# A change to a kernel

A Trainium2 kernel in Tile. Each change is traced through the code before it is run; then its result is given, and at the end why.

## The inputs

From the reference program:

~~~python
D_MODEL = 1024
BATCH = 1
SEQ = 1024
DEPTH = 2
CTX_LEN = 256
GRID_W = 64
N_MIXERS = 3
MIXER_POOL = 0
MIXER_ATTN = 1
MIXER_RET = 2
POOL_WINDOWS = (2, 4, 8, 16)
POOL_GROUP = D_MODEL // 4
ATTN_HEADS = 8
ATTN_KV_HEADS = 2
ATTN_HEAD_DIM = D_MODEL // ATTN_HEADS
ATTN_GROUP = ATTN_HEADS // ATTN_KV_HEADS
Q_BLOCK = 128
ROPE_THETA = 10000.0
RET_HEADS = 4
RET_DK = D_MODEL // RET_HEADS
RET_DV = 2 * D_MODEL // RET_HEADS
RET_CHUNK = 128
D_FF = 2816
CONV_WIDTH = 3
EPS = 1e-6
kernel_name = 'hybrid_pool_gqa_retention_convffn_dit'
_drawn_inputs = setup_inputs
def setup_inputs(seed: int = 0) -> dict:
    key = jax.random.key(seed)
    ks = jax.random.split(key, 22)
    n_pool, n_attn, n_ret = _layer_counts()
    d = D_MODEL
    def nrm(k, shape):
        return jax.random.normal(k, shape, jnp.float32)
    def w(k, shape, fan_in, gain=1.0):
        return nrm(k, shape) * (gain * fan_in ** -0.5)
    def ones_noise(k, shape):
        return 1.0 + 0.05 * nrm(k, shape)
    decay_base = jnp.asarray(np.log(2.0 ** (5 + np.arange(RET_HEADS)) - 1.0).astype(np.float32))
    return {
        'x': nrm(ks[0], (BATCH, SEQ, d)),
        'c': nrm(ks[1], (BATCH, d)),
        'ctx': nrm(ks[2], (BATCH, CTX_LEN, d)),
        'c_ctx': nrm(ks[3], (d,)),
        'ada_w': w(ks[4], (DEPTH, d, 6 * d), d, 0.5),
        'ada_b': 0.01 * nrm(ks[5], (DEPTH, 6 * d)),
        'norm_w': ones_noise(ks[6], (DEPTH, 2, d)),
        'pool_w': w(ks[7], (n_pool, 4, POOL_GROUP, POOL_GROUP), POOL_GROUP),
        'pool_b': 0.01 * nrm(ks[8], (n_pool, d)),
        'pool_scale': ones_noise(ks[9], (n_pool, d)),
        'attn_w_qkv': w(ks[10], (n_attn, d, (ATTN_HEADS + 2 * ATTN_KV_HEADS) * ATTN_HEAD_DIM), d),
        'attn_q_gain': ones_noise(ks[11], (n_attn, ATTN_HEAD_DIM)),
        'attn_k_gain': ones_noise(ks[12], (n_attn, ATTN_HEAD_DIM)),
        'attn_w_o': w(ks[13], (n_attn, ATTN_HEADS * ATTN_HEAD_DIM, d), ATTN_HEADS * ATTN_HEAD_DIM),
        'ret_w_in': w(ks[14], (n_ret, d, 2 * RET_HEADS * RET_DK + 2 * RET_HEADS * RET_DV), d),
        'ret_decay_logit': decay_base[None, None, :] + 0.1 * nrm(ks[15], (n_ret, 2, RET_HEADS)),
        'ret_gn_w': ones_noise(ks[16], (n_ret, RET_HEADS * RET_DV)),
        'ret_w_out': w(ks[17], (n_ret, RET_HEADS * RET_DV, d), RET_HEADS * RET_DV),
        'ffn_w_up': w(ks[18], (DEPTH, d, 2 * D_FF), d),
        'ffn_conv_w': w(ks[19], (DEPTH, CONV_WIDTH, 2 * D_FF), CONV_WIDTH),
        'ffn_conv_b': 0.01 * nrm(ks[20], (DEPTH, 2 * D_FF)),
        'ffn_w_down': w(ks[21], (DEPTH, D_FF, d), D_FF),
    }
def setup_inputs(seed=0):
    import zlib
    import numpy as np
    out = dict(_drawn_inputs(seed))
    spreads = {}
    factors = {'ctx': 8.0,
     'c_ctx': 3.441,
     'ada_b': 3.839,
     'pool_b': 8.0,
     'pool_scale': 3.914,
     'attn_q_gain': 8.0,
     'attn_k_gain': 8.0,
     'ffn_conv_b': 8.0}
    for name, (base, spread) in spreads.items():
        noise = np.random.default_rng([zlib.crc32(name.encode()), seed]).standard_normal(out[name].shape)
        drawn = base * np.exp(spread * noise) if base else spread * noise
        out[name] = __import__('jax').numpy.asarray(drawn.astype(out[name].dtype))
    for name, factor in factors.items():
        out[name] = (out[name] * factor).astype(out[name].dtype)
    return out
~~~

## The kernel

This version passes the check below. Parts that the changes do not touch are left out, as marked.

~~~python
from contextlib import ExitStack
import numpy as np
import concourse.bass as bass
import concourse.tile as tile
from concourse import mybir
from concourse.masks import make_identity
from concourse._compat import with_exitstack
F32 = mybir.dt.float32
F32R = mybir.dt.float32r
AF = mybir.ActivationFunctionType
ALU = mybir.AluOpType
AX = mybir.AxisListType
PSUM = bass.MemoryType.PSUM
DRAM = bass.MemoryType.DRAM
P = 128
D = 1024
KT = D // P
LAT = 1024
CTX = 256
TOK = LAT + CTX
NT = TOK // P
NLT = LAT // P
DFF = 2816
NJ = DFF // P
HEADS = 8
KVH = 2
HD = 128
EPS = 1e-6
GRID_W = 64
ROPE_THETA = 10000.0
WINDOWS = (2, 4, 8, 16)
SEGS = ((0, LAT), (LAT, CTX))
HEAP = 216
TM = 176
CH0 = ((0, 512), (512, 512), (1024, 256))
BAND = sum(P + w - 1 for w in WINDOWS)
BOFF = [sum(P + v - 1 for v in WINDOWS[:g]) for g in range(4)]
EOFF = [sum(v // 2 for v in WINDOWS[:g]) for g in range(4)]
EOFF += [sum(v // 2 for v in WINDOWS) + sum(v // 2 - 1 for v in WINDOWS[:g]) for g in range(4)]
EDGE = sum(v - 1 for v in WINDOWS)
CH1 = ((0, 512), (512, 512))
def _rope_table():
    pos = np.arange(LAT)
    axis = HD // 2
    inv = np.float32(ROPE_THETA) ** (-np.arange(0, axis, 2, dtype=np.float32) / np.float32(axis))
    row = (pos // GRID_W).astype(np.float32)[:, None] * inv
    col = (pos % GRID_W).astype(np.float32)[:, None] * inv
    t = np.concatenate([np.cos(row), np.cos(col), np.sin(row), np.sin(col)], axis=1)
    return np.ascontiguousarray(t.astype(np.float32))
def _band_table():
# ... lines 51 to 55 left out
        def block(q, count):
            inside = (p >= q - h) & (p < q + h)
            return inside * (np.float32(1) / count.astype(np.float32)) - (p == q).astype(np.float32)
# ... lines 59 to 66 left out
def backbone(ctx: ExitStack, tc: tile.TileContext, io, out: bass.AP, dbg=None):
# ... lines 68 to 71 left out
    dram = ctx.enter_context(tc.tile_pool(name="dram", bufs=1, space=DRAM))
    x2_d = dram.tile([LAT, D], F32, name="x2_d")
    row_d = dram.tile([4, D], F32, name="row_d")
    nc.alloc_sbuf_tensor("arena", [P, HEAP * 256], F32)
    arena0 = nc.sbuf_base - HEAP * 1024
    cp = ctx.enter_context(tc.tile_pool(name="const", bufs=1))
    pp = ctx.enter_context(tc.tile_pool(name="psum", bufs=1, space=PSUM))
    ident = cp.tile([P, P], F32, name="ident")
    ones = cp.tile([P, 2, 32], F32, name="ones")
    c_t = cp.tile([P, KT, 32], F32, name="c_t")
    cols = cp.tile([P, 160], F32, name="cols")
    conv = [cp.tile([P, 4, 2 * NJ], F32, name=f"conv{l}") for l in range(2)]
    gain = cp.tile([P, 2, HD], F32, name="gain")
    mod = cp.tile([P, 2, 6, 2, KT], F32, name="mod")
    mixa = cp.tile([P, 2, KT], F32, name="mixa")
    mixb = cp.tile([P, 2, KT], F32, name="mixb")
    st = cp.tile([P, 4, 16], F32, name="st")
    hs = cp.tile([P, 4, 4, 8], F32, name="hs")
    stt = cp.tile([P, 8, 4], F32, name="stt")
    placed = {}
    psum = pp.tile([P, 8 * 512], F32, name="psum")
    def at(kb, *shape, r=False):
        n, o = int(np.prod(shape)), int(round(kb * 1024))
        key = o, n, r
        if key not in placed:
            placed[key] = nc.alloc_sbuf_tensor_at(
                f"a{o}_{n}{'r' if r else ''}", [P, n], F32R if r else F32, offset=arena0 + o).ap()
        v = placed[key]
        if len(shape) == 2:
            v = v.rearrange("p (a b) -> p a b", b=shape[1])
        elif len(shape) == 3:
            v = v.rearrange("p (a b c) -> p a b c", b=shape[1], c=shape[2])
        return v
    class Ring:
        def __init__(self, items):
            self.items, self.n = list(items), 0
        def __call__(self):
            self.n += 1
            return self.items[(self.n - 1) % len(self.items)]
    def bank(b):
        return psum[:, b * 512 : (b + 1) * 512]
    tm_lat, tm_ctx = at(TM, NLT, D), at(TM + 4 * NLT, NT - NLT, D)
    def tm(i, *cut):
        v = tm_lat[:, i] if i < NLT else tm_ctx[:, i - NLT]
        return v[:, cut[0] : cut[1]] if cut else v
    def tm_pair(i):
        return tm_lat[:, i : i + 2] if i < NLT else tm_ctx
    make_identity(nc, ident)
    nc.gpsimd.memset(ones, 0.0)
    for s in range(2):
        nc.gpsimd.memset(ones[:, s, s : s + 1], 1.0)
    nc.gpsimd.memset(c_t, 0.0)
    def split(hi, lo, src, lo_eng=None):
        nc.scalar.copy(hi, src)
        (lo_eng or nc.gpsimd).tensor_tensor(out=lo, in0=src, in1=hi.bitcast(F32), op=ALU.subtract)
    def mm3(ps, lh, ll, rh, rl, first, last):
        nc.tensor.matmul(ps, lh, rh, start=first, stop=False)
        nc.tensor.matmul(ps, lh, rl, start=False, stop=False)
        nc.tensor.matmul(ps, ll, rh, start=False, stop=last)
    def rstd_a(ss, n_mean, m, r):
        nc.vector.tensor_scalar(out=m, in0=ss, scalar1=1.0 / n_mean, scalar2=EPS, op0=ALU.mult, op1=ALU.add)
        nc.scalar.activation(r, m, AF.Sqrt)
    def rstd_b(m, r, t):
        nc.vector.reciprocal(r, r)
        nc.vector.scalar_tensor_tensor(out=t, in0=m, scalar=-0.5, in1=r, op0=ALU.mult, op1=ALU.mult)
        nc.vector.tensor_tensor(out=t, in0=t, in1=r, op=ALU.mult)
        nc.vector.scalar_tensor_tensor(out=r, in0=t, scalar=1.5, in1=r, op0=ALU.add, op1=ALU.mult)
    def rstd_from(ss, n_mean, m, r, t):
        rstd_a(ss, n_mean, m, r)
        rstd_b(m, r, t)
    todo = []
    def on(t, *fns):
        for fn in fns:
            todo.append((t, len(todo), fn))
    raw = Ring(at(160 + 4 * q, D) for q in range(4))
    dts = [(at(10 * k, TOK, r=True), at(10 * k + 5, TOK, r=True)) for k in range(KT)]
    pwl = [(at(o, 4, 2, 256, r=True), at(o + 8, 4, 2, 256, r=True)) for o in (88, 120)]
    pwr = at(144, 4, 2, 256)
    bands = [at(112 + 2.125 * v, BAND) for v in range(3)]
    scaled = [at(112 + 2.125 * (3 + i), BAND) for i in range(NT)]
    edges = at(139.75, EDGE)
    zero = at(152, 512, r=True)[0:1]
    ones_t, stage, rcc, r0 = (at(156 + 0.5 * q, P) for q in range(4))
    r1, rc = at(152, P), [at(152.5 + 0.5 * q, P) for q in range(4)]
    arow0, shrow = Ring(at(158 + q, 256) for q in range(2)), at(154.5, 256)
    mixrow = [at(80 + 4 * s, D) for s in range(2)]
    brow = [at(144 + 4 * s, D) for s in range(2)]
    xh2 = [at(o, D) for o in (104, 108, 112, 116, 96, 100, 136, 140, 148, 132)]
    ys = Ring(at(o, D) for o in (140, 136))
    one = Ring(bank(b) for b in range(7))
    nc.gpsimd.memset(ones_t, 1.0)
    for i in range(NT):
        src = x_in[i * P : (i + 1) * P] if i < NLT else ctx_in[(i - NLT) * P : (i - NLT + 1) * P]
# ... lines 165 to 170 left out
            nc.sync.dma_start(rcc[8:16], io["c_ctx"].rearrange("(k p) -> k p", p=P))
    def rows_load():
        nc.sync.dma_start(r0[0:48], ada_b_rows(io, 0))
        nc.sync.dma_start(r0[48:80], io["norm_w"].rearrange("l s (k p) -> (l s k) p", p=P))
        nc.sync.dma_start(r0[80:88], io["pool_b"].rearrange("l (k p) -> (l k) p", p=P))
        nc.sync.dma_start(r0[88:96], io["pool_scale"].rearrange("l (k p) -> (l k) p", p=P))
    def rows_load2():
        nc.sync.dma_start(r1[0:48], ada_b_rows(io, 1))
        for l in range(2):
            nc.sync.dma_start(rc[2 * l][0:88], io["ffn_conv_w"][l, 0:2].rearrange("t (k p) -> (t k) p", p=P))
            nc.sync.dma_start(rc[2 * l + 1][0:44], io["ffn_conv_w"][l, 2].rearrange("(k p) -> k p", p=P))
            nc.sync.dma_start(rc[2 * l + 1][44:88], io["ffn_conv_b"][l].rearrange("(k p) -> k p", p=P))
        nc.sync.dma_start(gain[:, 0], io["attn_q_gain"].partition_broadcast(P).rearrange("p a b -> p (a b)"))
        nc.sync.dma_start(gain[:, 1], io["attn_k_gain"].partition_broadcast(P).rearrange("p a b -> p (a b)"))
    loads, loaded, used = [], {}, set()
    units0 = (1, 2, 0, 4, 3, 5)
    tenant = {}
    def queue(key, kb, fn):
        loads.append((tenant.get(kb), fn))
        tenant[kb] = key
    def pump(key=None):
        used.add(key)
        while loads and loads[0][0] in used:
            loads.pop(0)[1]()
    def queue_ada(n, kb):
        def fn():
            u, k = units0[n // KT], n % KT
            loaded[n] = at(kb, D)
            nc.sync.dma_start(loaded[n], ada_w[0, k * P : (k + 1) * P, u * D : (u + 1) * D])
        queue(n, kb, fn)
    def pw_in():
        for g in range(4):
            nc.sync.dma_start(pwr[:, g], io["pool_w"][0, g].rearrange("(k p) c -> p k c", p=P))
    adab = [cols[:, 16:64], cols[:, 112:160]]
    normw = cols[:, 64:96].rearrange("p (l s k) -> p l s k", l=2, s=2)
    poolb = cols[:, 96:104]
    poolscale = cols[:, 104:112]
    def rows_in(src, a, b):
        pt, n = one(), b - a
        nc.tensor.transpose(pt[:, 0:n], src[0:n], ident[0:n, 0:n])
        nc.vector.tensor_copy(cols[:, a:b], pt[:, 0:n])
    def silu_c():
        nc.scalar.activation(c_t[:, :, 0], cols[:, 0:8], AF.Silu)
        nc.scalar.activation(c_t[:, :, 1], cols[:, 8:16], AF.Silu)
    def rows_in2():
        pt = bank(6)
        nc.tensor.transpose(pt[:, 0:48], r1[0:48], ident[0:48, 0:48])
        nc.vector.tensor_copy(cols[:, 112:160], pt[:, 0:48])
        for l in range(2):
            pt = bank(6)
            nc.tensor.transpose(pt[:, 0:88], rc[2 * l][0:88], ident[0:88, 0:88])
            nc.tensor.transpose(pt[:, 88:176], rc[2 * l + 1][0:88], ident[0:88, 0:88])
            nc.vector.tensor_copy(conv[l], pt[:, 0:176].rearrange("p (t k) -> p t k", t=4))
    def to_row(src, n, r, ps, stg):
        nc.tensor.transpose(ps[0 : n * KT, 0:P], src, ident)
        nc.vector.tensor_copy(stg[0 : n * KT], ps[0 : n * KT, 0:P])
        nc.sync.dma_start(row_d[r : r + n].rearrange("s (k p) -> (s k) p", p=P), stg[0 : n * KT])
    def row_in(dst, r):
        nc.sync.dma_start(dst, row_d[r : r + 1].partition_broadcast(P).rearrange("p a b -> p (a b)"))
    def ada_mm(n):
        wt, k, ps = loaded.pop(n), n % KT, bank(7)[:, 0:256]
        for j in range(4):
            nc.tensor.matmul(
                ps[32 * j : 32 * j + 32], c_t[:, k, :], wt[:, j * 256 : (j + 1) * 256],
                start=k == 0, stop=k == KT - 1, tile_position=(0, 32 * j))
        pump(n)
    def turned_rows(row, pt):
        for b in range(2):
            nc.tensor.transpose(pt[:, b * P : (b + 1) * P], row[:, b * P : (b + 1) * P], ident)
        return pt[:, 0:256].rearrange("p (b j r) -> p b j r", b=2, j=4)
    def ada_row():
        row = arow0()
        nc.vector.tensor_copy(row, bank(7)[:, 0:256])
        arows.append(row)
    arows = []
    def ada_turn(u, pt):
        ptv = turned_rows(arows.pop(), pt)
        bias = adab[0][:, u * 8 : u * 8 + 8].rearrange("p (j b) -> p b j", b=2)
        for s in range(2):
            nc.vector.tensor_tensor(
                out=mod[:, 0, u, s].rearrange("p (j b) -> p b j", b=2), in0=ptv[:, :, :, s], in1=bias, op=ALU.add)
    def scale_cols(l, sub, streams):
        for s in range(streams):
            m = mod[:, l, 3 * sub + 1, s]
            nc.vector.scalar_tensor_tensor(
                out=m, in0=m, scalar=1.0, in1=normw[:, l, sub], op0=ALU.add, op1=ALU.mult)
    ss, mm_, rs, tt_ = (st[:, q, 0:NT] for q in range(4))
    def square(i, out_, on_act):
        if on_act:
            nc.scalar.activation(out_, tm(i), AF.Square, accum_out=ss[:, i : i + 1])
        else:
            nc.vector.scalar_tensor_tensor(
                out=out_, in0=tm(i), scalar=1.0, in1=tm(i), op0=ALU.mult, op1=ALU.mult, accum_out=ss[:, i : i + 1])
    def rstd_of(a, b):
        rstd_from(ss[:, a:b], D, mm_[:, a:b], rs[:, a:b], tt_[:, a:b])
    def make_bands():
        nc.gpsimd.memset(ys.items[0][0:1], 0.0)
        nc.scalar.copy(zero, ys.items[0][0:1, 0:512])
        o = 0
        for v in (1, 2):
            nc.gpsimd.tensor_copy(bands[v], bands[0])
            for g, w in enumerate(WINDOWS):
                n = w // 2 if v == 1 else w // 2 - 1
                q = BOFF[g] + (w // 2 - 1 if v == 1 else P)
                if n:
                    nc.gpsimd.tensor_copy(bands[v][:, q : q + n], edges[:, o : o + n])
                o += n
    def scale_band(i):
        v = 1 if i in (0, NLT) else 2 if i in (NLT - 1, NT - 1) else 0
        nc.vector.tensor_scalar(out=scaled[i], in0=bands[v], scalar1=rs[:, i : i + 1], scalar2=1.0,
                                op0=ALU.mult, op1=ALU.mult)
    def window(kt, o, n):
        g = kt // 2
        w = WINDOWS[g]
        so, sn = next((a, m) for a, m in SEGS if a <= o < a + m)
        tiles = list(range(o // P, (o + n) // P))
        tiles += [i for i in (tiles[0] - 1, tiles[-1] + 1) if so <= i * P < so + sn]
        parts = []
        for i in tiles:
            first = i * P - w // 2 + 1
            a, b = max(first, o), min(i * P + P + w // 2, o + n)
            if a < b:
                parts.append((i, a, b, BOFF[g] - first))
        ps = one()
        nc.tensor.matmul(ps[:, 0:n], zero[:, 0:P], zero[:, 0:n], start=True, stop=False)
        for q, (i, a, b, sh) in enumerate(parts):
            nc.tensor.matmul(ps[:, a - o : b - o], tm(i, kt * P, (kt + 1) * P), scaled[i][:, a + sh : b + sh],
                             start=False, stop=q == len(parts) - 1)
        hi, lo = (d[:, o : o + n] for d in dts[kt])
        split(hi, lo, ps[:, 0:n], nc.vector)
    def fold_scale(s, kt):
        g, b = divmod(kt, 2)
        hi, lo, a = pwl[s][0][:, g, b], pwl[s][1][:, g, b], mod[:, 0, 1, s, kt : kt + 1]
        nc.scalar.activation(hi, pwr[:, g, b], AF.Copy, scale=a)
        nc.vector.scalar_tensor_tensor(out=lo, in0=pwr[:, g, b], scalar=a, in1=hi.bitcast(F32),
                                       op0=ALU.mult, op1=ALU.subtract)
    pairs = Ring(psum[:, q * D : (q + 1) * D] for q in range(2))
    def mix_cols():
        for s in range(2):
            nc.vector.tensor_tensor(out=mixa[:, s], in0=mod[:, 0, 2, s], in1=poolscale, op=ALU.mult)
    def mix(i):
        s = int(i >= NLT)
        ps = pairs()
        for g in range(4):
            for b in range(2):
                hi, lo = (d[:, i * P : (i + 1) * P] for d in dts[2 * g + b])
                mm3(ps[:, g * 256 : (g + 1) * 256], hi, lo, pwl[s][0][:, g, b], pwl[s][1][:, g, b], b == 0, b == 1)
        mixps[i] = ps
    mixps = {}
    def mix_out(i, eng):
        y = ys()
        nc.vector.tensor_tensor(out=y, in0=mixps.pop(i), in1=mixrow[int(i >= NLT)], op=ALU.mult)
        eng.tensor_tensor(out=tm(i), in0=tm(i), in1=y, op=ALU.add)
    zs = at(152, KT, 32)
    def shift_a():
        nc.gpsimd.memset(zs, 0.0)
        for s in range(2):
            sh = mod[:, 0, 0, s]
            for g, w in enumerate(WINDOWS):
                k2 = slice(2 * g, 2 * g + 2)
                nc.vector.tensor_scalar(out=zs[:, k2, s], in0=sh[:, k2], scalar1=float(w), scalar2=1.0 / w,
                                        op0=ALU.mult, op1=ALU.mult)
            nc.vector.tensor_tensor(out=zs[:, :, s], in0=zs[:, :, s], in1=sh, op=ALU.subtract)
    def shift_b(ps):
        for b in range(2):
            for g in range(4):
                nc.tensor.matmul(ps[32 * g : 32 * g + 32, 0:256], zs[:, 2 * g + b], pwr[:, g, b],
                                 start=b == 0, stop=b == 1, tile_position=(0, 32 * g))
        nc.vector.tensor_copy(shrow, ps[:, 0:256])
    def shift_c(ps):
        ptv = turned_rows(shrow, ps)
        for s in range(2):
            m = mixb[:, s].rearrange("p (g b) -> p b g", b=2)
            nc.vector.tensor_tensor(out=m, in0=ptv[:, :, :, s], in1=poolb.rearrange("p (g b) -> p b g", b=2), op=ALU.add)
            nc.vector.tensor_tensor(out=mixb[:, s], in0=mixb[:, s], in1=mixa[:, s], op=ALU.mult)
    def add_bias(i, eng):
        eng.tensor_tensor(out=tm(i), in0=tm(i), in1=brow[int(i >= NLT)], op=ALU.add)
    def square2(i):
        square(i, xh2[i], True)
    def norm2(i):
        nc.vector.tensor_scalar(out=xh2[i], in0=tm(i), scalar1=rs[:, i : i + 1], scalar2=None, op0=ALU.mult)
    def arrive(n):
        return 20.9 + 1.46 * n + 3 * (n > KT)
    raw_kb = (160, 164, 168, 172)
    tenant.update({kb: "windows" for kb in (112, 116)})
    slots = 2 * (raw_kb + (80, 84, 104, 108)) + 2 * (raw_kb + (104, 108, 112, 116)) + 2 * raw_kb
    for n in range(5 * KT):
        queue_ada(n, slots[n])
        if n == 7:
            queue("pw", None, pw_in)
    rows_load()
    on(8, lambda: rows_in(rcc, 0, 16), silu_c)
    on(9, make_bands)
    on(25, lambda: rows_in(r0, 16, 112))
    junk = Ring(at(64 + 4 * q, D) for q in range(4))
    for i in range(NT):
        on(5 + 1.46 * i, lambda i=i: square(i, junk(), i % 2 == 0))
    on(12.8, lambda: rstd_of(0, 5))
    on(20.5, lambda: rstd_of(5, NT))
    for i in range(NT):
        on(15 if i < 5 else 22.5, lambda i=i: scale_band(i))
    for kt in range(KT):
        on(15.8 + 1.4 * kt, lambda kt=kt: window(kt, 0, 512))
        on(28 + 1.8 * kt, lambda kt=kt: window(kt, 512, 512))
        on(42 + 0.8 * kt, lambda kt=kt: window(kt, LAT, CTX))
    on(49, lambda: pump("windows"))
    for n in range(5 * KT):
        on(arrive(n), lambda n=n: ada_mm(n))
    for q, u in enumerate(units0[:5]):
        t = arrive(KT * q + 7) + 0.1
        on(t, ada_row)
        on(t + 1.3, lambda u=u, q=q: ada_turn(u, bank(6)))
    on(arrive(7) + 1.5, lambda: scale_cols(0, 0, 2))
    for s in range(2):
        for kt in range(KT):
            on((33.5, 50)[s] + 0.4 * kt, lambda s=s, kt=kt: fold_scale(s, kt))
    t = arrive(15) + 1.5
    on(t, mix_cols, lambda: to_row(mixa, 2, 2, bank(6), stage), lambda: [row_in(mixrow[s], 2 + s) for s in range(2)])
    t = arrive(23) + 1.5
    on(t, shift_a)
    on(t + 2, lambda: shift_b(bank(6)))
    on(t + 4, lambda: shift_c(bank(6)))
    on(t + 6, lambda: to_row(mixb, 2, 0, bank(6), stage), lambda: [row_in(brow[s], s) for s in range(2)])
    on(t + 8, rows_load2)
    on(86, rows_in2)
    on(arrive(31) + 1.5, lambda: scale_cols(0, 1, 2))
    for n, i in enumerate((0, 1, 2, 3, 8, 9, 4, 5, 6, 7)):
        t = 48 + 3.5 * n
        on(t, lambda i=i: mix(i))
        t = max(t + 3, 53 + 2.4 * n)
        on(t, lambda i=i: mix_out(i, nc.gpsimd))
        t = max(t + 3.5, 70 + 1.2 * n)
        on(t, lambda i=i: add_bias(i, nc.vector))
        on(t + 2 if i < 4 else 87, lambda i=i: square2(i))
        if i < 4:
            on(77, lambda i=i: norm2(i))
    on(76.5, lambda: rstd_of(0, 4))
    h2 = {0: (at(0, KT, 512, r=True), at(16, KT, 512, r=True)),
          512: (at(32, KT, 512, r=True), at(48, KT, 512, r=True)),
          LAT: (at(64, KT, CTX, r=True), at(72, KT, CTX, r=True))}
    hfr = Ring(at(152 + 2 * q, 512) for q in range(4))
    last = NJ - 1
    T3 = 0.648
    def ps_up(half, o, n):
        a = half * LAT + o if o < LAT else 2 * LAT + half * CTX + o - LAT
        return psum[:, a : a + n]
    class Ffn:
        def __init__(self, l, h, chunks, segs, raws, wups, wdns, ctx_fold, g_slots, cs, smalls):
            self.l, self.h, self.chunks, self.segs = l, h, chunks, segs
            self.T = sum(n for _, n in chunks)
            self.raws, self.wups, self.wdns, self.ctx_fold = raws, wups, wdns, ctx_fold
            self.g_slots, self.cs, self.small = g_slots, cs, smalls
            self.w_up = io["ffn_w_up"][l].rearrange("(k p) f -> p k f", p=P)
            self.raw, self.wd, self.g, self.c = {}, {}, {}, {}
            self.all_steps = [(half, o, n, k) for half in range(2) for o, n in chunks for k in range(KT)]
        def load(self, j, part, slot=None):
            wt = self.raws() if slot is None else slot
            if part < 2:
                c = part * DFF + j * P
                nc.sync.dma_start(wt.rearrange("p (k f) -> p k f", k=KT), self.w_up[:, :, c : c + P])
            else:
                nc.sync.dma_start(wt, io["ffn_w_down"][self.l, j * P : (j + 1) * P])
            self.raw[j, part] = wt
        def split_up(self, j, half):
            split(*self.wups[half], self.raw.pop((j, half)).rearrange("p (k f) -> p k f", k=KT))
        def fold(self, j):
            wt = self.raw[j, 2]
            if self.ctx_fold is not None:
                nc.gpsimd.tensor_tensor(out=self.ctx_fold, in0=wt, in1=self.g2[1], op=ALU.mult)
            nc.gpsimd.tensor_tensor(out=wt, in0=wt, in1=self.g2[0], op=ALU.mult)
        def split_down(self, j, slot=None):
            sl = slot or self.wdns()
            split(*sl[0], self.raw.pop((j, 2)))
            if self.ctx_fold is not None:
                split(*sl[1], self.ctx_fold)
            self.wd[j] = sl
        def up(self, half, o, n, k):
            hh, hlo = self.h[o]
            wh, wl = self.wups[half]
            mm3(ps_up(half, o, n), wh[:, k], wl[:, k], hh[:, k], hlo[:, k], k == 0, k == KT - 1)
        def unit(self, j, i, half):
            gh, gl = self.g[j]
            wh, wl = self.wd[j][int(i >= NLT)]
            ps = self.small()
            c = half * 512
            mm3(ps, gh[:, i * P : (i + 1) * P], gl[:, i * P : (i + 1) * P], wh[:, c : c + 512], wl[:, c : c + 512],
                True, True)
            y = tm(i, c, c + 512)
            nc.vector.tensor_tensor(out=y, in0=y, in1=ps, op=ALU.add)
        def ident(self, j, half, a, b):
            cv, f = conv[self.l], half * NJ + j
            nc.scalar.activation(self.cs[half][:, a:b], ps_up(half, a, b - a), AF.Identity,
                                 scale=cv[:, 1, f : f + 1], bias=cv[:, 3, f : f + 1])
        def taps(self, j, half, a, b):
            cv, f = conv[self.l], half * NJ + j
            so, sn = next((o, n) for o, n in self.segs if o <= a < o + n)
            c = self.cs[half]
            def tap(t, lo, hi, d):
                nc.vector.scalar_tensor_tensor(
                    out=c[:, lo:hi], in0=ps_up(half, lo + d, hi - lo), scalar=cv[:, t, f : f + 1],
                    in1=c[:, lo:hi], op0=ALU.mult, op1=ALU.add)
            return [lambda: tap(0, max(a, so + 1), b, -1), lambda: tap(2, a, min(b, so + sn - 1), 1)]
        def silu(self, a, b):
            nc.scalar.activation(self.cs[0][:, a:b], self.cs[0][:, a:b], AF.Silu)
        def gate(self, j, a, b):
            c0, c1 = (c[:, a:b] for c in self.cs)
            nc.vector.tensor_tensor(out=c0, in0=c0, in1=c1, op=ALU.mult)
            gh, gl = self.g[j]
            split(gh[:, a:b], gl[:, a:b], c0, nc.vector)
        def conv_all(self, j, half):
            for so, sn in self.segs:
                self.ident(j, half, so, so + sn)
            return [op for so, sn in self.segs for op in self.taps(j, half, so, so + sn)]
        def conv_b(self, j, single):
            ops = self.conv_all(j, 1)
            if single and j + 1 < last:
                self.split_down(j)
            for op in ops:
                op()
            self.g[j] = self.g_slots()
            self.gate(j, 0, self.T)
        def units_of(self, j, first=()):
            tiles = list(first) + [i for i in range(self.T // P) if i not in first]
            return [(j, i, half) for i in tiles for half in range(2)]
        def block(self, j, steps, acts, units, lag):
            done = 0
            for si, s in enumerate(steps):
                self.up(*s)
                for a in acts.get(si, ()):
                    a()
                want = len(units) * max(0, si + 1 - lag) // (len(steps) - lag)
                while done < want:
                    self.unit(*units[done])
                    done += 1
        def steady(self, j, steps, units, lag, pops, side, single):
            n = len(steps)
            mid = n // 2
            acts = {}
            def add(si, fn):
                acts.setdefault(si, []).append(fn)
            add(0, lambda: self.load(j + 1, 0))
            if j:
                add(6, lambda: self.split_up(j, 1))
            add(mid, lambda: [self.load(j + 1, p) for p in (1, 2)])
            add(mid + 2, lambda: self.fold(j))
            if not single:
                add(mid + 5, lambda: self.split_down(j))
            used = 1 + max(si for si, st_ in enumerate(steps) if st_[0] == 0)
            add(max(mid + 8, used), lambda: self.split_up(j + 1, 0))
            def conv_a():
                ops = self.conv_all(j, 0)
                gap = max(1, (n - mid - 4) // (len(ops) + 1))
                for q, op in enumerate(ops):
                    add(mid + 1 + gap * (q + 1), op)
                add(mid + 2 + gap * len(ops), lambda: self.silu(0, self.T))
            if j:
                add(mid - 1, conv_a)
            for p in pops:
                add(p, lambda: side and side.pop(0)())
            self.block(j, steps, acts, units, lag)
            if not j:
                for op in self.conv_all(j, 0):
                    op()
                self.silu(0, self.T)
            self.conv_b(j, single)
    def hl(kb, *shape):
        n = int(np.prod(shape)) / 256
        return at(kb, *shape, r=True), at(kb + n, *shape, r=True)
    f0 = Ffn(0, h2, CH0, SEGS, raw, (hl(80, KT, P), hl(88, KT, P)), Ring([(hl(96, D), hl(104, D))]), at(156, D),
             Ring([hl(112, TOK)]), (at(122, TOK), at(127, TOK)), Ring(bank(b) for b in (5, 6, 7)))
    def play(pe, acts):
        acts = sorted(acts, key=lambda a: a[0])
        t = n = 0
        for dur, fn in pe:
            while n < len(acts) and acts[n][0] <= t + 1e-6:
                acts[n][1]()
                n += 1
            fn()
            t += dur
        for _, fn in acts[n:]:
            fn()
    def span(pe):
        return sum(d for d, _ in pe)
    def ups(f, half, o):
        n = next(n for a, n in f.chunks if a == o)
        return [(T3 * n / 512, lambda k=k: f.up(half, o, n, k)) for k in range(KT)]
    def unit_items(f, us):
        return [(T3, lambda u=u: f.unit(*u)) for u in us]
    def zip_items(a, b):
        return [x for p in zip(a, b) for x in p]
    def conv_acts(f, j, half, a, b, t):
        tp_ = f.taps(j, half, a, b)
        r = [(t, lambda: f.ident(j, half, a, b)), (t + 0.7, tp_[0]), (t + 1.3, tp_[1])]
        if half == 0:
            r.append((t + 2.0, lambda: f.silu(a, b)))
        return r
    co, ce = LAT, 511
    f0.g[0] = f0.g_slots()
    def queue_ffn(j, part, kb):
        queue((j, part, 0), kb, lambda: f0.load(j, part, at(kb, D)))
# ... lines 571 to 578 left out
    def split_first(part):
        f0.split_up(0, part)
        pump((0, part, 0))
# ... lines 582 to 588 left out
    turn_no = [0]
    def turn_h2(o, n, kt, banks):
        pt = banks()
        a = o // P
        for q in range(n // P):
            nc.tensor.transpose(pt[:, q * P : (q + 1) * P], xh2[a + q][:, kt * P : (kt + 1) * P], ident)
        s = 0 if o < LAT else 1
        sc, sh = mod[:, 0, 4, s, kt : kt + 1], mod[:, 0, 3, s, kt : kt + 1]
        hi, lo = (h[:, kt] for h in h2[o])
        f = hfr()[:, 0:n]
        nc.vector.tensor_scalar(out=f, in0=pt[:, 0:n], scalar1=sc, scalar2=sh, op0=ALU.mult, op1=ALU.add)
# ... lines 600 to 603 left out
    def ada_last(k):
        ada_mm(5 * KT + k)
        if k == KT - 1:
            ada_row()
            ada_turn(5, bank(7)[:, 256:512])
            to_row(mod[:, 0, 5], 2, 0, bank(7), stage)
            for s in range(2):
                row_in(g2rows[s], s)
    tp = Ring(bank(b) for b in (5, 6, 7))
    g2rows = [at(148 + 4 * s, D) for s in range(2)]
    f0.g2 = g2rows
    ctx.enter_context(tc.manual_schedule())
    t3, t2 = Ring(bank(b) for b in (5, 6, 3)), Ring(bank(b) for b in (5, 6))
    turns = [(0.44, lambda kt=kt, o=o: turn_h2(o, 512, kt, t3)) for o in (0, 512) for kt in range(KT)]
    turns += [(0.22, lambda kt=kt: turn_h2(co, CTX, kt, t2)) for kt in range(KT)]
    ada5 = [(0.5, lambda k=k: ada_last(k)) for k in range(KT)]
    order = ups(f0, 0, 0) + ups(f0, 1, 0) + ups(f0, 0, 512) + ups(f0, 0, co) + ups(f0, 1, 512) + ups(f0, 1, co)
# ... lines 621 to 627 left out
    acts += conv_acts(f0, 0, 0, 0, ce, 12) + conv_acts(f0, 0, 1, 0, ce, 21)
    acts += conv_acts(f0, 0, 0, ce, LAT, 29) + conv_acts(f0, 0, 0, co, TOK, 33)
    acts += [(33, lambda: f0.split_up(1, 0)), (35, lambda: f0.fold(0)), (37, lambda: f0.split_down(0))]
    acts += conv_acts(f0, 0, 1, ce, LAT, 38) + conv_acts(f0, 0, 1, co, TOK, 41)
    acts += [(41.5, lambda: f0.gate(0, 0, LAT)), (43.5, lambda: f0.gate(0, LAT, TOK))]
    play(pe, acts)
    rows = {2: 2, 5: 3}
# ... lines 635 to 638 left out
    def ada_load(n):
        if n < len(ada_list):
            u, k = ada_list[n]
            nc.sync.dma_start(arow[n % 2], ada_w[1, k * P : (k + 1) * P, u * D : (u + 1) * D])
# ... lines 643 to 648 left out
            def op(s=s, acc=acc):
                cc, wt = c_t[:, k, s : s + 1], arow[n % 2]
                if k == 0:
                    nc.vector.tensor_scalar(out=acc, in0=wt, scalar1=cc, scalar2=None, op0=ALU.mult)
                else:
                    nc.vector.scalar_tensor_tensor(out=acc, in0=wt, scalar=cc, in1=acc, op0=ALU.mult, op1=ALU.add)
                if s == streams - 1:
                    ada_load(n + 2)
# ... lines 657 to 660 left out
    def ada_reduce(u, streams):
# ... lines 662 to 664 left out
        def add_up():
            ps = f0.small()[:, 0:256]
            for s, acc in enumerate(av):
                for j in range(4):
                    nc.tensor.matmul(
                        ps[32 * j : 32 * j + 32], ones[:, s], acc[:, j * 256 : (j + 1) * 256],
                        start=s == 0, stop=s == streams - 1, tile_position=(0, 32 * j))
            nc.vector.tensor_copy(row, ps)
        def turn():
            pt = f0.small()
            for b in range(2):
                nc.tensor.transpose(pt[:, b * P : (b + 1) * P], row[:, b * P : (b + 1) * P], ident)
            ptv = pt[:, 0:256].rearrange("p (b j r) -> p b j r", b=2, j=4)
            for s in range(streams):
                nc.vector.tensor_tensor(out=mod[:, 1, u, s].rearrange("p (j b) -> p b j", b=2), in0=ptv[:, :, :, s],
                                        in1=bias, op=ALU.add)
            if u in (1, 4):
                scale_cols(1, u // 3, streams)
        ops = [add_up, turn]
        if u in rows:
            ops.append(lambda: to_row(mod[:, 1, u, 0], 1, rows[u], f0.small(), av[0][:, 256 : 256 + P]))
        return ops
    for n in range(len(ada_list)):
# ... lines 688 to 690 left out
    for j in range(1, last):
        f0.steady(j, f0.all_steps, f0.units_of(j - 1), 15, (10, 13, 17, 20, 23, 46), side, True)
    assert not side
    NQKV = (HEADS + 2 * KVH) * HD
    w_qkv = io["attn_w_qkv"][0].rearrange("(k p) f -> p k f", p=P)
    wq = {2: hl(0, KT, 512), 0: hl(32, KT, 512), 1: (at(80, KT, 512, r=True), at(64, KT, 512, r=True))}
    h1s = [hl(148, KT, P), hl(96, KT, P)]
    xh_, xf_ = at(104, D), at(108, D)
    kth, ktl = hl(112, KVH, TOK)
    NH = HEADS + KVH
# ... lines 701 to 705 left out
    def wq_load(cg, q):
        wt = raw().rearrange("p (k f) -> p k f", k=2)
        nc.sync.dma_start(wt, w_qkv[:, 2 * q : 2 * q + 2, cg * 512 : (cg + 1) * 512])
        wraws[cg, q] = wt
    def wq_split(cg, q, eng=None):
        hi, lo = (w[:, 2 * q : 2 * q + 2] for w in wq[cg])
        split(hi, lo, wraws.pop((cg, q)), eng)
    def stream(i):
        return int(i >= NLT)
    def norm_a(i, xh):
        nc.scalar.activation(xh, tm(i), AF.Square, accum_out=st[:, 0, i : i + 1])
        rstd_a(st[:, 0, i : i + 1], D, st[:, 1, i : i + 1], st[:, 2, i : i + 1])
    def norm_b(i, xh):
        rstd_b(st[:, 1, i : i + 1], st[:, 2, i : i + 1], st[:, 3, i : i + 1])
        nc.scalar.activation(xh, tm(i), AF.Copy, scale=st[:, 2, i : i + 1])
    def turn_tile(i, l, sub, xh, f, hi, lo, banks, on_act=False):
        s = stream(i)
        for hf in range(2):
            pt = banks()
            for q in range(4):
                nc.tensor.transpose(pt[:, q * P : (q + 1) * P], xh[:, (4 * hf + q) * P : (4 * hf + q + 1) * P], ident)
            for q in range(4):
                kt = 4 * hf + q
                o, sc, sh = (f[:, kt * P : (kt + 1) * P], mod[:, l, 3 * sub + 1, s, kt : kt + 1],
                             mod[:, l, 3 * sub, s, kt : kt + 1])
                if on_act:
                    nc.scalar.activation(o, pt[:, q * P : (q + 1) * P], AF.Identity, scale=sc, bias=sh)
# ... lines 733 to 736 left out
    def prep_a(i):
        if i < NLT:
            nc.sync.dma_start(x2_d[i * P : (i + 1) * P], tm(i))
        if dbg is not None:
            nc.sync.dma_start(dbg[1, i * P : (i + 1) * P], tm(i))
        norm_a(i, xh_)
    def rope_in(i):
        nc.sync.dma_start(css[i % 2].rearrange("p a b -> p (a b)"), io["rope"][i * P : (i + 1) * P])
    def prep_s(i):
        norm_b(i, xh_)
    def prep_b(i, on_act=False):
        turn_tile(i, 1, 0, xh_, xf_, *h1s[i % 2], tp, on_act)
    mmb = Ring(bank(b) for b in (4, 0, 1, 2, 3))
    def project(i, cg, bank_=None):
        hh, hlo = h1s[i % 2]
# ... lines 752 to 754 left out
        def mm(k):
            if not k:
                ps.append(mmb() if bank_ is None else bank_)
            mm3(ps[0], hh[:, k], hlo[:, k], wh[:, k], wl[:, k], k == 0, k == KT - 1)
        def evac():
            if cg < 2:
                nc.scalar.copy(qk[:, 4 * cg : 4 * cg + 4].rearrange("p h d -> p (h d)"), ps[0])
            else:
                nc.scalar.copy(qk[:, HEADS:NH].rearrange("p h d -> p (h d)"), ps[0][:, 0:256])
                nc.scalar.copy(vlat[:, i] if i < NLT else vc[:, i - NLT], ps[0][:, 256:512])
        return [(T3, lambda k=k: mm(k)) for k in range(KT)] + [(0, evac)]
    def shape_qk(i, which, part):
# ... lines 767 to 777 left out
        if part == 1:
            rstd_b(h_[:, 1], h_[:, 2], h_[:, 3])
            nc.vector.tensor_tensor(out=qv, in0=qv, in1=h_[:, 2, :, None].broadcast_to([P, nh, HD]), op=ALU.mult)
        eng = nc.gpsimd if which == "q" else nc.vector
        if part == 1:
            eng.tensor_tensor(out=qv, in0=qv, in1=gain[:, int(which == "k"), None].broadcast_to([P, nh, HD]),
                              op=ALU.mult)
            return
# ... lines 786 to 788 left out
        x1b, x2b = q4[:, :, :, 0], q4[:, :, :, 1]
        cosv, sinv = (css[i % 2][:, e, None].broadcast_to([P, nh, 64]).rearrange("p h (a d) -> p h a d", a=2)
                      for e in range(2))
        tv = tmp.rearrange("p h d -> p (h d)").rearrange("p (e h a d) -> p e h a d", e=2, a=2, d=32)
# ... lines 793 to 798 left out
    def turn_q(i, banks):
        for hf in range(2):
            pt = banks()
            for q in range(4):
                nc.tensor.transpose(pt[:, q * P : (q + 1) * P], qks[i % 2][:, 4 * hf + q], ident)
            nc.scalar.copy(tm(i, hf * 512, (hf + 1) * 512), pt)
    def turn_k(i):
        pt = tp()
        for q in range(KVH):
            nc.tensor.transpose(pt[:, q * P : (q + 1) * P], qks[i % 2][:, HEADS + q], ident)
        kv_ = pt[:, 0 : KVH * P].rearrange("p (h t) -> p h t", h=KVH)
        split(kth[:, :, i * P : (i + 1) * P], ktl[:, :, i * P : (i + 1) * P], kv_, nc.vector)
# ... lines 811 to 814 left out
    def shape_acts(i, which, *times):
        n = 3 if i < NLT else 2
        return [(t, lambda p=p: shape_qk(i, which, p)) for p, t in enumerate(times[:n])]
    pe = (ups(f0, 0, co) + ups(f0, 0, 0) + ups(f0, 1, co)
          + zip_items(ups(f0, 1, 0), unit_items(f0, u20[0:4] + u21[0:4]))
          + zip_items(ups(f0, 0, 512), unit_items(f0, u20[4:12]))
          + zip_items(ups(f0, 1, 512), unit_items(f0, u20[12:20])))
    acts = (conv_acts(f0, last, 0, co, co + CTX, 3.5) + conv_acts(f0, last, 0, 0, ce, 8.2)
            + conv_acts(f0, last, 1, co, co + CTX, 10.4) + [(12.2, lambda: f0.gate(last, co, co + CTX))]
            + conv_acts(f0, last, 1, 0, ce, 20.9) + [(23.5, lambda: f0.gate(last, 0, ce))]
            + conv_acts(f0, last, 0, ce, LAT, 31.2))
    acts += [(0, lambda: f0.split_up(last, 1)), (0.5, lambda: f0.split_down(last - 1)),
             (1, lambda: f0.fold(last)), (8, lambda: f0.split_down(last, (hl(132, D), hl(140, D))))]
    acts += [(t, lambda q=q: wq_load(2, q)) for q, t in enumerate((0.6, 1.1, 3, 9))]
    acts += [(t, lambda q=q: wq_split(2, q)) for q, t in enumerate((20.9, 22, 24.5, 26.5))]
    acts += [(t, lambda q=q: wq_load(0, q)) for q, t in enumerate((27, 29, 31, 33))]
    acts += [(19.5, lambda: prep_a(8)), (22.6, lambda: prep_s(8)), (25, lambda: prep_b(8, True))]
    play(pe, acts)
    pe = (unit_items(f0, u21[4:10]) + [(0.9, lambda: prep_b(9, True))] + project(8, 2) + unit_items(f0, u21[10:16])
          + [(0.9, lambda: prep_b(0))] + unit_items(f0, u21[16:20]) + project(9, 2) + [(0.2, lambda: turn_k(8))])
    acts = conv_acts(f0, last, 1, ce, LAT, 0) + [(2.2, lambda: f0.gate(last, ce, LAT))]
    acts += [(0.1, lambda: prep_a(9)), (2.6, lambda: prep_s(9)), (5.5, lambda: prep_a(0)), (8, lambda: prep_s(0))]
    acts += [(t, lambda q=q: wq_split(0, q)) for q, t in enumerate((0.5, 1.5, 7, 8.5))]
# ... lines 838 to 871 left out
    NHG = HEADS // KVH
    NU = NLT * KVH
    vh, vl = hl(0, NT, KVH * HD)
    probs = [at(o, TOK) for o in (20, 25, 148, 104, 153, 96, 142, TM + 32, 137)]
    qsp = [(at(30, NHG, P, r=True), at(109, NHG, P, r=True)), (at(TM + 37, NHG, P, r=True), at(101, NHG, P, r=True))]
    qsp1 = hl(32, NHG, P)
    pts = Ring(hl(o, 512) for o in (160, 164, 168, 172))
    ptb = Ring(bank(b) for b in (5, 6))
    woh, wol = hl(32, KT, D)
    woraw = Ring([at(132, D)])
    def q_split(u):
        i, kv = divmod(u, KVH)
        qh, ql = qsp1 if u == 1 else qsp[u % 2]
        split(qh, ql, tm(i, kv * 512, (kv + 1) * 512).rearrange("p (h t) -> p h t", h=NHG))
    def score(u, h):
        i, kv = divmod(u, KVH)
        qh, ql = qsp1 if u == 1 else qsp[u % 2]
        par = h % 2
        parts = ((0, 512), (512, 512), (1024, 256)) if par == 0 else ((256, 512), (768, 512), (0, 256))
        if not u:
            parts = sorted(parts, key=lambda c: (c[0] < LAT <= c[0] + c[1], c[0]))
        for o, n in parts:
            mm3(psum[:, par * TOK + o : par * TOK + o + n], qh[:, h], ql[:, h],
                kth[:, kv, o : o + n], ktl[:, kv, o : o + n], True, True)
    def soft_max(u, h):
        par = h % 2
        pb, s_ = probs[(4 * u + h) % len(probs)], stt[:, 4 * (u % 2) + h]
        nc.vector.tensor_scalar(out=pb, in0=psum[:, par * TOK : (par + 1) * TOK], scalar1=-1.0, scalar2=None,
                                op0=ALU.mult, op1=ALU.min, accum_out=s_[:, 0:1])
    def soft_exp(u, h):
        pb, s_ = probs[(4 * u + h) % len(probs)], stt[:, 4 * (u % 2) + h]
        nc.scalar.activation(pb, pb, AF.Exp, scale=-1.0, bias=s_[:, 0:1], accum_out=s_[:, 1:2])
    def soft_div(u, h):
        pb, s_ = probs[(4 * u + h) % len(probs)], stt[:, 4 * (u % 2) + h]
        nc.vector.reciprocal(s_[:, 2:3], s_[:, 1:2])
        nc.gpsimd.tensor_scalar(out=pb, in0=pb, scalar1=s_[:, 2:3], scalar2=1.0, op0=ALU.mult, op1=ALU.mult)
    turned = {}
    def turn_p(n):
        u, k = divmod(n, NT)
        pt = ptb()
        for h in range(NHG):
            nc.tensor.transpose(pt[:, h * P : (h + 1) * P], probs[(4 * u + h) % len(probs)][:, k * P : (k + 1) * P], ident)
        turned[n] = pts()
        split(*turned[n], pt, nc.vector)
    def pv(n):
        u, k = divmod(n, NT)
        i, kv = divmod(u, KVH)
        ph, pl = turned.pop(n)
        mm3(bank(7), vh[:, k, kv * HD : (kv + 1) * HD], vl[:, k, kv * HD : (kv + 1) * HD], ph, pl, k == 0, k == NT - 1)
        if k == NT - 1:
            nc.scalar.copy(tm(i, kv * 512, (kv + 1) * 512), bank(7))
    wos = {}
    def wo_load(k):
        wos[k] = woraw()
        nc.sync.dma_start(wos[k], io["attn_w_o"][0, k * P : (k + 1) * P])
    def wo_split(k):
        split(woh[:, k], wol[:, k], wos.pop(k))
    def v_split(a, b, src):
        split(vh[:, a:b], vl[:, a:b], src, nc.vector)
    LOOK = 3
    TS, TT = 2.5 * T3, 0.44
    pe = ([(TS, lambda h=h: score(0, h)) for h in range(NHG)] + project(NLT - 1, 1, bank(7)) + [(0.9, lambda: turn_q(NLT - 2, ptb))]
          + [(TS, lambda: score(1, 0))] + [(TT, lambda n=n: turn_p(n)) for n in range(LOOK)])
    acts = []
# ... lines 936 to 944 left out
    NTOT = NU * NT
# ... lines 946 to 976 left out
    for i in range(NLT if dbg is not None else 0):
        nc.sync.dma_start(dbg[3, i * P : (i + 1) * P], tm(i))
    h3 = {0: (at(112, KT, 512, r=True), at(0, KT, 512, r=True)), 512: (at(16, KT, 512, r=True), at(152, KT, 512, r=True))}
    osp = [hl(96, KT, P), hl(140, KT, P)]
    grow, g2r = at(104, D), at(128, D)
    xr = at(148, D)
    xh_, xf_ = at(132, D), at(136, D)
    row_in(grow, 2)
    row_in(g2r, 3)
    raw1 = Ring([at(168, D)])
    f1 = Ffn(1, h3, CH1, SEGS[:1], raw1, ((at(172, KT, P, r=True), at(108, KT, P, r=True)), hl(TM + 32, KT, P)),
             Ring([(hl(32, D),), (hl(40, D),)]), None, Ring([hl(48, LAT)]), (at(56, LAT), at(60, LAT)),
             Ring(bank(b) for b in (4, 5, 6, 7)))
    f1.g2 = (g2r,)
    mmb = Ring(bank(b) for b in (0, 1, 2, 3))
    tp = Ring(bank(b) for b in (4, 5, 6, 7))
    def out_split(i):
        split(*osp[i % 2], tm(i).rearrange("p (h t) -> p h t", h=KT))
    def out_half(i, half):
        oh, ol = osp[i % 2]
        ps = mmb()
        c = half * 512
        for k in range(KT):
            mm3(ps, oh[:, k], ol[:, k], woh[:, k, c : c + 512], wol[:, k, c : c + 512], k == 0, k == KT - 1)
        v = tm(i, c, c + 512)
        nc.vector.tensor_tensor(out=v, in0=ps, in1=grow[:, c : c + 512], op=ALU.mult)
        nc.vector.tensor_tensor(out=v, in0=v, in1=xr[:, c : c + 512], op=ALU.add)
    def turn3(i):
        hi, lo = (h[:, :, (i % 4) * P : (i % 4 + 1) * P] for h in h3[i // 4 * 512])
        turn_tile(i, 1, 1, xh_, xf_, hi, lo, tp)
    def xr_load(i):
        nc.sync.dma_start(xr, x2_d[i * P : (i + 1) * P])
# ... lines 1009 to 1038 left out
    f1.split_down(last)
    f1.g[last] = hl(64, LAT)
    u20, u21 = f1.units_of(last - 1), f1.units_of(last)
    pe = (ups(f1, 0, 0) + ups(f1, 1, 0)[0:4] + zip_items(ups(f1, 1, 0)[4:8], unit_items(f1, u20[0:4]))
          + ups(f1, 0, 512)[0:2] + zip_items(ups(f1, 0, 512)[2:8], unit_items(f1, u20[4:10]))
          + ups(f1, 1, 512)[0:2] + zip_items(ups(f1, 1, 512)[2:8], unit_items(f1, u20[10:16])))
    acts = (conv_acts(f1, last, 0, 0, ce, 5.3) + conv_acts(f1, last, 1, 0, ce, 13) + [(15.4, lambda: f1.gate(last, 0, ce))]
            + conv_acts(f1, last, 0, ce, LAT, 22.1))
    play(pe, acts)
    acts = conv_acts(f1, last, 1, ce, LAT, 0) + [(2.2, lambda: f1.gate(last, ce, LAT))]
    pe = []
    for n, item in enumerate(unit_items(f1, u21)):
# ... lines 1051 to 1055 left out
def ada_b_rows(io, l):
    return io["ada_b"][l].rearrange("(k p) -> k p", p=P)
_INS = ["x", "c", "ctx", "c_ctx", "ada_w", "ada_b", "norm_w", "pool_w", "pool_b", "pool_scale",
        "attn_w_qkv", "attn_q_gain", "attn_k_gain", "attn_w_o",
        "ffn_w_up", "ffn_conv_w", "ffn_conv_b", "ffn_w_down"]
def kernel(**inputs):
# ... lines 1062 to 1068 left out
    for name, a in given.items():
        arrays[f"in_{name}_dram"] = a
        io[name] = nc.dram_tensor(f"in_{name}_dram", a.shape, mybir.dt.from_np(a.dtype), kind="ExternalInput").ap()
    out = nc.dram_tensor("out_0_dram", (1, LAT, D), F32, kind="ExternalOutput").ap()
    with tile.TileContext(nc, schedule_with_timeline_sim=True) as tc:
        backbone(tc, io, out)
    r = run_bass_kernel_spmd(nc, [arrays], core_ids=[0])
    return r.results[0]["out_0_dram"]
~~~

## The check

Each version is built for the chip and then run in the instruction-level simulator with its race detector on. The run must end, and the outputs must be finite and agree with the reference within bounds. A version can fail by a data race, a semaphore race, a deadlock, NaN or inf, wrong values, a read of memory that it has not written, or a refusal by the build. The simulator fills memory that was never written with NaN and refuses most reads of bytes that still belong to an earlier tile. Tile gives a tile its slot at its first write; tiles of one tag take their slots in the order in which the code first writes them, while other ready work may be reordered; a deadlock over slots is found when the kernel is built.

## Change 1, to the kernel above

~~~diff
--- before.py
+++ after.py
@@ -308,6 +308,14 @@
     def mix_cols():
         for s in range(2):
             nc.vector.tensor_tensor(out=mixa[:, s], in0=mod[:, 0, 2, s], in1=poolscale, op=ALU.mult)
+    def spread(dst, col):
+        y = ys()
+        nc.vector.tensor_tensor(
+            out=y.rearrange("p (k c) -> p k c", k=KT), in0=ident[:, None].broadcast_to([P, KT, P]),
+            in1=col[:, :, None].broadcast_to([P, KT, P]), op=ALU.mult)
+        for c, b in ((0, 4), (512, 5)):
+            nc.tensor.matmul(bank(b), ones_t, y[:, c : c + 512], start=True, stop=True)
+            nc.scalar.copy(dst[:, c : c + 512], bank(b))
     def mix(i):
         s = int(i >= NLT)
         ps = pairs()
@@ -385,12 +393,12 @@
         for kt in range(KT):
             on((33.5, 50)[s] + 0.4 * kt, lambda s=s, kt=kt: fold_scale(s, kt))
     t = arrive(15) + 1.5
-    on(t, mix_cols, lambda: to_row(mixa, 2, 2, bank(6), stage), lambda: [row_in(mixrow[s], 2 + s) for s in range(2)])
+    on(t, mix_cols, *(lambda s=s: spread(mixrow[s], mixa[:, s]) for s in range(2)))
     t = arrive(23) + 1.5
     on(t, shift_a)
     on(t + 2, lambda: shift_b(bank(6)))
     on(t + 4, lambda: shift_c(bank(6)))
-    on(t + 6, lambda: to_row(mixb, 2, 0, bank(6), stage), lambda: [row_in(brow[s], s) for s in range(2)])
+    on(t + 6, *(lambda s=s: spread(brow[s], mixb[:, s]) for s in range(2)))
     on(t + 8, rows_load2)
     on(86, rows_in2)
     on(arrive(31) + 1.5, lambda: scale_cols(0, 1, 2))
~~~

### Trace

1. The hunks, in order.
   - Hunk 1 adds `spread(dst, col)`. It takes a buffer from `ys()` (4 KiB at 140 or 136), writes identity times column, runs two fp32 matmuls with `ones_t` into banks 4 and 5, and copies each to `dst` on ScalarE.
   - Hunk 2, first edit: `mixrow[s]` (80, 84) now comes from `spread(mixrow[s], mixa[:, s])`, not through `row_d`.
   - Hunk 2, second edit: `brow[s]` (144, 148) comes from `spread(brow[s], mixb[:, s])`. `stage`, bank 6 and `row_d` drop out of both edits.

2. Is the arithmetic right? `y[p, k*128+c] = ident[p,c] * col[p,k]`. The all-ones stationary operand sums over p, so every output row holds `col[c,k]` at column k*128+c. The old path wrote `row_d` as `(s k) p`, read back at k*128+p. The layouts agree. Each matmul covers 512 fp32, one bank.

3. Does `ones_t` hold ones at both uses? It occupies 156 to 156.5 and is set by `nc.gpsimd.memset(ones_t, 1.0)`. Neighbours are `stage` at 156.5, `shrow` at 154.5 to 155.5, `rc` up to 154.5 and `arow0` from 158. `hfr` and the fold buffer at 156 belong to the later FFN phase. The printed lines leave it intact.

4. Banks 4 and 5: `pairs` uses banks 0 to 3, ada uses 7, and turns use 6. `one` rotates over 0 to 6 for windows, but each `window` finishes its group and its evacuation inside one call. No accumulation group is left open in banks 4 and 5 across a spread. The has_written rule in the Trainium skill's PSUM page is respected, since both matmuls use `start=True` in a bank with no open group. Each matmul is followed by its own ScalarE copy of that bank, and Tile orders the pair.

5. Destinations: 80 and 84 were ada slots for n = 4, 5, 12, 13. `arrive(13)` = 20.9 + 18.98 + 3 = 42.88, before the spread. `brow` at 144 to 152 lies over `pwr`. The last reader of `pwr` is `shift_b` at t+2, and the spread is at t+6. Both close.

6. Does the new scratch `y` hit anything live? With t = arrive(15) + 1.5, arrive(15) = 20.9 + 21.9 + 3 = 45.8, so the mixrow spreads run at 47.3. Nothing has called `ys()` before: `make_bands` uses `ys.items[0]` directly, and the first `mix_out` is at 53. So s=0 takes 140 to 144 and s=1 takes 136 to 140.

7. Who lives at 136 to 140? BAND = 129+131+135+143 = 538 floats, or 2152 bytes. `scaled[i]` starts at 112 + 2.125*(3+i). `scaled[8]` spans 135.375 to about 137.48, and `scaled[9]` spans 137.5 to about 139.6. Both are the context bands. The second `y` overwrites all of `scaled[9]` and the tail of `scaled[8]`.

8. When are those bands last read? `on(42 + 0.8 * kt, ... window(kt, LAT, CTX))` gives 42 for kt=0, 46.8 for kt=6 and 47.6 for kt=7. The spread at 47.3 falls between kt=6 and kt=7. That rests on the todo list being played by time. The insertion order supports this: `norm2` at 77 is appended before `rstd_of(0, 4)` at 76.5, whose result it reads. The player itself is not printed.

9. What does `window(7, 1024, 256)` read? g = 3 and BOFF[3] = 395, so it uses columns 395 to 537. In `scaled[8]` these start at 135.375 + 1.543 = 136.918, inside `y`. In `scaled[9]` they are also inside. Both context matmuls therefore use identity times `mixa` in place of the band times rstd.

10. Could dependency tracking repair it? No. It keeps program order, and program order now puts the write of `y` before the kt=7 reads. The accesses are ordered and the bytes initialised and finite, so neither a race nor an unwritten read results.

11. Does it reach the output? `dts[7]` for context columns feeds group 3 of `mix(8)` and `mix(9)`, changing 256 features of all 256 context tokens. The replaced coefficients lack the rstd factor on a context scaled by 8, so the error is large. The tokens then pass through the FFN into `kth`, `ktl` and `vc`, which latent attention reads with gains near 8.

12. The brow spreads at about 65 come after every window, so their use of 136 and 140 is harmless. The broadcast operands are fp32 SBUF views on VectorE, and PSUM is read only by ScalarE. No build rule is touched.

13. Ranking: the one fault is the second mixrow spread overwriting `scaled[8]` and `scaled[9]` 0.3 before their last reader. It is fixed in program order, so it should occur on every schedule. The forecast is finite but wrong results.

Verdict before the run: it gives wrong values (chance of passing: 5 in 100).

### Result

The version read memory that it had not written, or went out of bounds.

~~~text
RuntimeError: Attempt to read data for sbuf tensor a138624_538_125 (id: 58) accessed memory that's potentially conflicting with
  - a139264_1024_151 (line 97, id: 84)
~~~

## Trying a fix

Steps 7 to 9 found this. Offset 138624 is 135.375 KiB, `scaled[8]`, 538 floats long; 139264 with 1024 floats is the `ys()` buffer at 136 KiB. The spread at 47.3 takes it before `window(7, LAT, CTX)` at 47.6 reads the band, so both `mixrow` spreads must follow that window.

~~~diff
--- before.py
+++ after.py
@@ -394,5 +394,6 @@
             on((33.5, 50)[s] + 0.4 * kt, lambda s=s, kt=kt: fold_scale(s, kt))
     t = arrive(15) + 1.5
-    on(t, mix_cols, *(lambda s=s: spread(mixrow[s], mixa[:, s]) for s in range(2)))
+    on(t, mix_cols)
+    on(49, *(lambda s=s: spread(mixrow[s], mixa[:, s]) for s in range(2)))
     t = arrive(23) + 1.5
     on(t, shift_a)
~~~

At 49 every window is behind, so 136 to 140 holds no live band, and the first `mix_out`, at 53, still finds `mixrow` written. `mix` uses banks 0 to 3, the spreads 4 and 5, so the mix groups open no bank that a spread needs. The `brow` spreads come at about 65, after all bands. Left-out lines that touch `ones_t`, and the scheduler's treatment of the new order, are the remaining risks; both seem small. Chance of passing: 86 in 100.

The patched version passed the check.

The pass confirms that the fault lay in the order of the second `mixrow` spread and the last context window; the patch cures it and keeps both spreads (not run on a chip). That the queue times fix the code order rests on the player of `todo`, which is in the left-out lines; the message and the pass agree with it. "both `mixrow` spreads must follow that window" is too strong: the first uses 140, which holds no band, so moving the second alone, or giving it other scratch, would be another mend.

## Why change 1 failed

Most reads through one placed tensor are refused once another tensor has written its bytes and the first has not written them again; the rule comes from the check and the message. Before the change the first `ys()` came from `mix_out` at 53, after every window. A chip would likely be harmed (not run): in code order the kt = 7 matmuls take identity times `mixa` as band coefficients, giving wrong context features.

The trace in hindsight. Steps 6 to 9 reach the true cause, but the forecast outcome, wrong values, was wrong. Step 10 went wrong: "The accesses are ordered and the bytes initialised and finite, so neither a race nor an unwritten read results." Initialised bytes do not suffice. `at` makes separate tensors through `nc.alloc_sbuf_tensor_at` for the band and for `y`, so the read is refused before any value is compared. Step 13 repeats the reliance on finite results.

Step 9 gives one column range for both tiles, "columns 395 to 537". Recounted, tile 8 uses 402 up to 538 and tile 9 uses 395 up to 530, exclusive ends. The `scaled[8]` read starts at about 136.945, not 136.918. The overlap stands.

The trace named no second fault, and the patched version showed none.

To carry over. When a change takes a scratch buffer earlier from a ring laid over hand-placed memory, compare its new queue time with the last read of every tensor under those bytes. In this check most such overwrites are refused at the read, before they can show as wrong values, if the scratch and what it overwrites are separate tensors.
